# Hybrid gated-delta and retention layers with seven-product block projections

A Trainium2 kernel in Tile, and a series of changes to it. Each change is traced through the code, then its result is given.

The kernel runs a gated delta layer over four blocks of 512 tokens, then a retention layer of four heads over the same blocks, with 64 sample tokens handled beside the first retention block. Projections are matmuls on high and low float32r halves in three passes. From block `FIRST7` on, `quad` and `vquad` use a seven-product block scheme, with weights formed by `wstream` and by `prep`, which stores the combined V weights in `wh_d`. `_Pipe` decides in which order the generators trace their instructions. The tile framework adds the semaphores and passes each tag's slots from tile to tile in the order of first writes.

## The inputs

The reference program's inputs, by name, type and shape:

~~~text
x_prompt: float32 [1, 2048, 1024]
x_sample: float32 [8, 8, 1024]
state_gdn_ssm: float32 [1, 8, 8, 128, 128]
state_gdn_conv: float32 [1, 8, 3, 3072]
state_ret: float32 [1, 8, 4, 256, 512]
norm_w: float32 [2, 1024]
w_in_a: float32 [1, 1024, 4112]
conv_w_a: float32 [1, 4, 3072]
a_log_a: float32 [1, 8]
dt_bias_a: float32 [1, 8]
onorm_a: float32 [1, 128]
w_out_a: float32 [1, 1024, 1024]
w_in_b: float32 [1, 1024, 6144]
onorm_b: float32 [1, 4, 512]
w_out_b: float32 [1, 2048, 1024]
final_norm_w: float32 [1024]
~~~

## The kernel

This version passes the check below. Parts that the changes do not touch are left out, as marked.

~~~python
import math
from contextlib import ExitStack, contextmanager
import numpy as np
import concourse.bass as bass
import concourse.tile as tile
from concourse import mybir
from concourse._compat import with_exitstack
F32 = mybir.dt.float32
F32R = mybir.dt.float32r
AF = mybir.ActivationFunctionType
ALU = mybir.AluOpType
SEQ = 2048
D = 1024
NS = 64
AH = 8
BH = 4
EPS = 1e-6
TB = 512
PAST = 16384.0
_OUTS = lambda S: [
    ("yT", (D, S + NS)),
    ("ssm_p", (AH, 128, 128)),
# ... lines 23 to 28 left out
class _Pipe:
    def __init__(self, tc):
        self.tc = tc
        self.t = 0.0
        self.tasks = []
    def add(self, gen, prio, deps=(), lat=0.0, hp=0):
        k = _Task(gen, prio, [d for d in deps if d is not None and not d.done], self.t + lat, hp)
        self.tasks.append(k)
        return k
    def _runnable(self):
        return [k for k in self.tasks if all(d.done for d in k.deps)]
# ... lines 40 to 49 left out
    def pump(self):
        while True:
            c = [k for k in self._runnable() if k.ready <= self.t]
            if not c:
                return
            self._step(min(c, key=lambda k: (k.prio, k.ready)))
    def wait(self, *ks):
        for k in ks:
            while k is not None and not k.done:
                self.pump()
                if not k.done:
                    self.t = max(self.t, min(x.ready for x in self._runnable()))
    def drain(self):
        while self.tasks:
            self.wait(self.tasks[0])
class _Layer:
    pb = None
class _Task:
    def __init__(self, gen, prio, deps, ready, hp):
        self.gen, self.prio, self.deps, self.ready, self.hp, self.done = gen, prio, deps, ready, hp, False
@with_exitstack
def tile_hybrid(ctx: ExitStack, tc: tile.TileContext, a: dict, S: int):
    nc = tc.nc
    V, ACT, PL = nc.vector, nc.scalar, nc.gpsimd
    NB = S // TB
    SBO = 2
    XC = TB + NS
    pipe = _Pipe(tc)
    def mm(out, lhsT, rhs, start=True, stop=True):
        ins = nc.tensor.matmul(out, lhsT, rhs, start=start, stop=stop)
        n = rhs.free_size()
        pipe.t += (max(0.455 * n, 107.0) if rhs.dtype == F32R else max(1.667 * n, 110.0)) / 1000.0
        if PIN:
            tc.keep_in_program_order(ins)
        return ins
    def tr(out, x):
        p = x.shape[0]
        ins = nc.tensor.transpose(out, x, ident[:p, :p])
        pipe.t += 0.11
        if PIN:
            tc.keep_in_program_order(ins)
    cst = ctx.enter_context(tc.tile_pool(name="cst", bufs=1))
    sb = ctx.enter_context(tc.tile_pool(name="sb", bufs=1))
    dr = ctx.enter_context(tc.tile_pool(name="dr", bufs=1, space=bass.MemoryType.DRAM))
    ab = ctx.enter_context(tc.tile_pool(name="ab", bufs=1))
    ps = ctx.enter_context(tc.tile_pool(name="ps", bufs=1, space=bass.MemoryType.PSUM))
    def pp(name):
        return ps.tile([128, 512], F32, tag="pp", bufs=3, name=name)
    def pf(name):
        return ps.tile([128, 512], F32, tag="f", bufs=2, name=name)
    def pc(name):
        return ps.tile([128, 512], F32, tag="c", bufs=1, name=name)
    def po(name):
        return ps.tile([128, 512], F32, tag="o", bufs=2, name=name)
    def until(task):
        while task is not None and not task.done:
            yield 0.3
    v3 = lambda t, b: t.rearrange("p (a b) -> p a b", b=b)
    blk = lambda t: t.rearrange("p (g s) -> p g s", s=32)[:, :, 0:8]
    oct_ = lambda t: t.rearrange("p (g s) -> p g s", s=8)
    x1p_d = dr.tile([D, S + NS], F32, name="x1p_d")
    x1_d = dr.tile([D, S + NS], F32, name="x1_d")
    x2_d = dr.tile([D, S + NS], F32, name="x2_d")
    sr_d = dr.tile([BH, 128, 1024], F32, name="sr_d")
    wh_d = [dr.tile([8, 128, 1024], F32, name=f"wh_d{h}") for h in range(BH)]
    def const(name, shape, src, pool=cst):
        t = pool.tile(list(shape), F32, name=name)
        nc.sync.dma_start(t, src)
        return t
    mhalf = cst.tile([128, 8], F32, name="mhalf")
    phalf = cst.tile([128, 8], F32, name="phalf")
    PL.memset(mhalf, -0.5)
    ACT.activation(phalf, mhalf, AF.Copy, scale=-1.0)
    pre0 = []
    for k in range(2):
        t = ab.tile([128, 4, XC], F32, tag=f"OG{k}", name=f"x0{k}")
# ... lines 126 to 135 left out
    ssB = cst.tile([128, NB, 4], F32, name="ssB")
    ssBs = cst.tile([64, 1], F32, name="ssBs")
    wn, xn_, wp = [0, 2], [0, 3, 0], [None]
    B = _Layer()
    def xst(name, wide=True):
        if not wide and xn_[1] == 6:
            k = xn_[2] % 5
            xn_[2] += 1
            if k >= 3:
                return B.pb.tile([128, TB], F32, tag=f"p{k - 3}", name=name)
        else:
            k = xn_[0] % min(xn_[1], 3 if B.pb else 4)
            xn_[0] += 1
        return (pa if k == 3 else sb).tile([128, XC], F32, tag=f"xst{k}", name=name)
    def wtile():
        k = wn[0] % wn[1]
        wn[0] += 1
        return (wp[0] if k == 2 else sb).tile([128, 2, 1024], F32R, tag=f"w{k}", name="w")
    def wload(src):
        raw = sb.tile([128, 1024], F32, tag="wraw", bufs=2, name="wraw")
        w = wtile()
        nc.sync.dma_start(raw, src)
        ACT.copy(w[:, 0, :], raw)
        V.tensor_tensor(w[:, 1, :], raw, w[:, 0, :].bitcast(F32), op=ALU.subtract)
        return w
    def wload_ba():
        raw = sb.tile([128, 1024], F32, tag="wraw", bufs=2, name="wraw")
        w = wtile()
        r3, w3 = v3(raw[:, :512], 64), v3(w[:, 0, :], 128)
        nc.sync.dma_start(raw[:, :512], a["w_ba"])
        ACT.copy(w3[:, :, :64], r3)
        V.tensor_tensor(w3[:, :, 64:], r3, w3[:, :, :64].bitcast(F32), op=ALU.subtract)
        return w
    def split(hi, lo, x):
        ACT.copy(hi, x)
        V.tensor_tensor(lo, x, hi.bitcast(F32), op=ALU.subtract)
    PASSES = ((0, 0), (0, 1), (1, 0))
    def passes(w, k, ba):
        if ba:
            c = 128 * k
            both, hi = (w[:, 0, c : c + 128], 0, 128), (w[:, 0, c : c + 64], 1, 64)
            return (both, hi) if k == 0 else (hi, both)
        return [(w[:, wl, k * 128 : (k + 1) * 128], xl, 128) for wl, xl in PASSES]
    def proj(wk, xk, nk, width, second=pp):
        ss = [(0, width)] if width <= 512 else [(0, width // 2), (width // 2, width)]
        pst = [pp("pp"), second("pp")][: len(ss)]
        for k in range(nk):
            for i, (wl, xl) in enumerate(PASSES):
                for (s, e), p in zip(ss, pst):
                    mm(p[:, : e - s], wk(k, wl), xk(k, xl)[:, s:e],
                       start=(k == 0 and i == 0), stop=(k == nk - 1 and i == 2))
            if k < nk - 1:
                pipe.pump()
        return [(p, s, e) for (s, e), p in zip(ss, pst)]
    def colproj2(ws, xk, width, ba=False):
        h = width // 2
        if width <= 512:
# ... lines 193 to 195 left out
        for k in range(8):
            for j, (w, out) in enumerate(zip(ws, pst)):
                ks = passes(w, k, ba and j == 0)
                for i, (wk, xl, m) in enumerate(ks):
# ... lines 200 to 204 left out
        return pst
    def colproj(src, xk, width, second=pp):
        w = wload(src)
        return proj(lambda k, wl: w[:, wl, k * 128 : (k + 1) * 128], xk, 8, width, second)
    def pieces(pst, lo, hi):
        out = []
        for p, s, e in pst:
            l, h = max(s, lo), min(e, hi)
            if l < h:
                out.append((p[:, l - s : h - s], l - lo, h - lo))
        return out
    def rstd_of(ms, out, rows, n):
        V.tensor_scalar(ms, ms, 1.0 / D, EPS, op0=ALU.mult, op1=ALU.add)
        PL.tensor_tensor(out, ms, mhalf[:rows, :n], op=ALU.pow)
    def bcast_rstd(r, rs, name):
        rb = sb.tile([128, XC], F32, tag="rb", name=name)
# ... lines 221 to 229 left out
    def build_xn(src, n, layer, rb, width, pre=None):
        xn = []
        for k in range(8):
# ... lines 233 to 239 left out
            t = sb.tile([128, XC], F32, tag="tmp", bufs=2, name="xt")
            V.scalar_tensor_tensor(t[:, :width], xs[:, :width], nw[:, layer, k : k + 1], rb[:, :width],
                                   op0=ALU.mult, op1=ALU.mult)
            if k % 2 == 0:
                xp = sb.tile([128, 2, 2, XC], F32R, tag=f"xn{k // 2}", name=f"xn{k // 2}")
# ... lines 245 to 251 left out
    pa = sa.enter_context(tc.tile_pool(name="pa", bufs=1))
    dA = ctx.enter_context(tc.tile_pool(name="dA", bufs=2, space=bass.MemoryType.DRAM))
# ... lines 254 to 266 left out
    tail = pa.tile([128, 24, 3], F32, name="tail")
    PL.memset(tail, 0.0)
    CS = dr.tile([24, 128, NS], F32, name="CS")
    ZS = pa.tile([128, AH, NS], F32, name="ZS")
    Sst = []
    for g in range(4):
        s = pa.tile([128, 2, 128], F32, name=f"Sst{g}")
        Sst.append(s)
    stA = [None, None]
    def stats_A(n, cs):
        if cs[0] == 0:
            stA[0] = sb.tile([128, 8], F32, tag="ss", bufs=2, name="ss")
            stA[1] = sb.tile([128, 8], F32, tag="rr", bufs=2, name="rr")
        ss, rr = stA
        for c in cs:
            xt = sb.tile([128, 1024], F32, tag="wraw", bufs=2, name="xnat")
# ... lines 283 to 287 left out
    def stats_0(pre):
        acc = sb.tile([128, XC], F32, tag="rb", name="acc0")
# ... lines 290 to 292 left out
        ss = sb.tile([128, 8], F32, tag="ss", bufs=2, name="ss")
        rr = sb.tile([128, 8], F32, tag="rr", bufs=2, name="rr")
# ... lines 295 to 302 left out
    def gates(ba, nq, samp, out):
        N8 = nq * 8
        def sm(name, keep=False):
            tag = ("s_" if samp and keep else "g_") + name
            return pa.tile([128, 4, 8], F32, tag=tag, bufs=1 if samp or not keep else 2, name=name)[:, :nq, :]
# ... lines 308 to 313 left out
        gt = pa.tile([128, 4, 40], F32, tag="gt", name="gt")[:, :nq, :]
# ... lines 315 to 351 left out
        gr = pa.tile([32, 128], F32, tag="gr", name="gr")
        V.tensor_copy(gr[:N8], gtp[:N8, :128])
        Gd = dA.tile([4, 8, 128], F32, tag="Gds" if samp else "Gd", name="Gd")
# ... lines 355 to 358 left out
    def front_k(x, gt, nq, hsl, samp):
        nh = hsl.stop - hsl.start
        QK = x.QK
        u8 = lambda t: v3(t, nh)
        Gb = ab.tile([128, 8, 128], F32, tag="gd", bufs=2, name="Gb")
        for q in range(nq):
            nc.sync.dma_start(Gb[:, q * nh : (q + 1) * nh, :], gt["Gd"][q, hsl].partition_broadcast(128))
        dec = ab.tile([128, 8, 128], F32, tag="gd", bufs=2, name="dec")
        x.Kd = Kd = pa.tile([128, 8, 128], F32, tag="Kd", bufs=2, name="Kd")
        n2 = pa.tile([128, 8], F32, tag="n2", bufs=2, name="n2")
# ... lines 369 to 378 left out
        rc = pa.tile([128, 8], F32, tag="rc", bufs=2, name="rc")
        V.reciprocal(rc, n2)
        Bv = pa.tile([128, 8], F32, tag="Bv", bufs=2, name="Bv")
        V.tensor_tensor(u8(Bv), gt["beta"][:, :, hsl], u8(rc), op=ALU.mult)
        nk = pa.tile([128, 8], F32, tag="nk", bufs=2, name="nk")
        PL.tensor_tensor(nk, n2, phalf, op=ALU.pow)
        kds = pa.tile([128, 8], F32, tag="kds", bufs=2, name="kds")
        V.tensor_tensor(u8(kds), gt["ks"][:, :, hsl], u8(Bv), op=ALU.mult)
        X = ab.tile([128, 8, 128], F32, tag="X", bufs=2, name="X")
# ... lines 388 to 402 left out
        if samp:
            x.el = pa.tile([128, 8, 4], F32, tag="el", name="el")
            V.tensor_copy(x.el.unsqueeze(3), Gb.rearrange("p u (g s) -> p u g s", s=32)[:, :, :, 7:8])
        x.X, x.dec, x.Gb, x.nk, x.kds = X, dec, Gb, nk, kds
    def front_x(x, samp):
        X = x.X
        sl = dA.tile([4, 8, 32, 32], F32, tag="sl", name="sl")
# ... lines 410 to 412 left out
        LP = ab.tile([128, 32, 32], F32, tag="LP", name="LP")
        VP = pa.tile([128, 32, 8], F32, tag="VP", name="VP")
# ... lines 415 to 418 left out
        for m in range(nst):
            n = nst - m
            ncol = m // 4 + 1
            tm = pa.tile([128, 256], F32, tag="tm", name="tm")
# ... lines 423 to 427 left out
        XP = v3(pa.tile([128, 256], F32, tag="tm", name="XP"), 32)
        ACT.copy(XP, VP.rearrange("p r c -> p c r"))
        sx = dA.tile([32, 8, 4, 32], F32, tag="sx", name="sx")
# ... lines 431 to 439 left out
        VD = pa.tile([128, 8, 64], F32, tag="VD", name="VD")
# ... lines 441 to 473 left out
    def front_q(x):
        QK, dec, Gb, kds = x.QK, x.dec, x.Gb, x.kds
        Am = pa.tile([128, 8, 128], F32, tag="Am", name="Am")
        Kd = x.Kd
        eq = pa.tile([128, 8], F32, tag="eq", bufs=2, name="eq")
# ... lines 479 to 496 left out
    def front_v(x, VTq):
        vn = pa.tile([128, 8, 128], F32, tag="vn", name="vn")
# ... lines 499 to 510 left out
    def post(gen):
        posts.append(pipe.add(gen, 1, [posts[-1]]))
    def gdn_on(o, u0, x):
        ss = pa.tile([128, 2], F32, tag="oss", bufs=2, name="oss")
        on = pa.tile([128, 2, 128], F32, tag="on", bufs=2, name="on")
        for j in range(2):
            ACT.activation(on[:, j, :], o[:, j, :], AF.Square, scale=128.0 ** -0.5, accum_out=ss[:, j : j + 1])
        so = pa.tile([128, 2], F32, tag="so", bufs=2, name="so")
# ... lines 519 to 522 left out
    def gdn_post(on, fin, z=None):
        yield LAT_O
        yield from until(z)
        oT = v3(pf("oT"), 128)
        for j in range(2):
            tr(oT[:, j, :], on[:, j, :])
        fin(oT)
    def chain(n, g, x, gt, OG):
        eGl = gt["eGl"]
        hsl = slice(2 * g, 2 * g + 2)
        S_ = Sst[g]
        QK, X, Am, Kd, vn = x.QK, x.X, x.Am, x.Kd, x.vn
        for c in range(4):
# ... lines 536 to 541 left out
            else:
                for hh in range(2):
                    mm(ks[:, hh, :], QK[:, u0 + hh, 0, :], S_[:, hh, :])
                cy = pa.tile([128, 2, 128], F32, tag="cy", name="cy")
# ... lines 546 to 556 left out
            y = pa.tile([128, 2, 128], F32, tag="y", name="y")
# ... lines 558 to 569 left out
            def fin(oT, c=c):
                og = pa.tile([128, 2, 128], F32, tag="og", bufs=2, name="og")
                tk = slice(c * 128, (c + 1) * 128)
                V.scalar_tensor_tensor(og, oT[:, 0:2], onA[:, 0:1], x.Z[:, :, tk], op0=ALU.mult, op1=ALU.mult)
                split(OG[:, :, 0, tk], OG[:, :, 1, tk], og)
# ... lines 575 to 579 left out
    def sample_cs(ct):
        cs = pa.tile([128, 4, NS], F32, tag="cp", bufs=2, name="cs")
        nc.sync.dma_start(cs, CS[ct : ct + 4].rearrange("c p t -> p c t"))
        return cs
    def sample_qkv(s, x):
        QK = ring(x).rearrange("p a b c -> p (a b c)")[:, :2048].rearrange("p (u t d) -> p u t d", u=8, t=2)
        PL.memset(QK, 0.0)
        for t in range(2):
            cs = sample_cs(8 * (1 - t) + 4 * s)
            for u in range(8):
                tok = slice(32 * (u // 4), 32 * (u // 4) + 32)
                PL.tensor_copy(blk(QK[:, u, t, :]), oct_(cs[:, u % 4, tok]))
        x.QK = QK
    def sample_v(s, q):
        VT = pa.tile([128, TB], F32, tag="acc", bufs=2, name="VTs")
        VT = v3(VT, 128)
        PL.memset(VT, 0.0)
        cs = sample_cs(16 + 4 * s)
        for u in range(4):
            PL.tensor_copy(blk(VT[:, u, :]), oct_(cs[:, u, 32 * q : 32 * q + 32]))
        return lambda u: VT[:, u, :]
    def chain_s(s, x):
        QK, X, Am, Kd, vn = x.QK, x.X, x.Am, x.Kd, x.vn
        for up in range(4):
# ... lines 604 to 624 left out
            cy = pa.tile([128, 2, 128], F32, tag="cy", name="cy")
# ... lines 626 to 632 left out
            y = pa.tile([128, 2, 128], F32, tag="y", name="y")
# ... lines 634 to 639 left out
            for j in range(2):
                st = S4[j]
                ye = pa.tile([128, TB], F32, tag="acc", bufs=2, name="ye")
# ... lines 643 to 651 left out
            def fin(oT, u0=u0, tok=tok):
                for j in range(2):
                    h = 4 * s + (u0 + j) % 4
                    V.scalar_tensor_tensor(oct_(ZS[:, h, tok]), blk(oT[:, j, :]), onA[:, 0:1],
                                           oct_(ZS[:, h, tok]), op0=ALU.mult, op1=ALU.mult)
            post(gdn_post(on, fin))
    def conv_tile(pst, ct, dst, samp):
        acc = pa.tile([128, TB], F32, tag="acc", bufs=2, name="acc")
# ... lines 660 to 671 left out
        p = pa.tile([128, 3 + TB], F32, tag="cp", bufs=2, name="cp")
# ... lines 673 to 680 left out
        if samp:
            (ap, _, _), = pieces(pst, TB, XC)
            q = pa.tile([128, 8, 11], F32, tag="cps", name="cps")
# ... lines 684 to 686 left out
            as_ = pa.tile([128, 8, 8], F32, tag="as", bufs=2, name="as_")
# ... lines 688 to 693 left out
    def outproj_A(n, r, OG):
        width = XC if n == SBO else TB
        acc = sb.tile([128, XC], F32, tag="rb", name="ssacc") if r == 1 else None
# ... lines 697 to 722 left out
    def sqsum(acc, x, k):
        if k == 0:
            ACT.activation(acc, x, AF.Square)
        else:
            t = sb.tile([128, XC], F32, tag="tmp", bufs=2, name="sqt")
            t = t[:, : acc.shape[1]]
            ACT.activation(t, x, AF.Square)
            V.tensor_tensor(acc, acc, t, op=ALU.add)
    def colsum(acc, n, samp):
        p = pf("csum")
        for c in range(4):
            mm(p[:, c : c + 1], acc[:, c * 128 : (c + 1) * 128], ones[:, 0:1])
        V.tensor_copy(ssB[:, n, :], p[:, 0:4])
        if samp:
            mm(p[:64, 4:5], acc[:, TB:XC], ones[:, 0:1])
            V.tensor_copy(ssBs, p[:64, 4:5])
        yield 0.0
# ... lines 740 to 743 left out
    def add_front(x, gt, nq, hsl, samp):
        x.fk = pipe.add(front_k(x, gt, nq, hsl, samp), 3, [x.g, last["fq"]], LAT_E, hp=HP_K)
        x.fx = pipe.add(front_x(x, samp), 2, [x.fk, last["fx"]], hp=HP_X)
        last["fx"] = x.fx
    def add_fq(x):
        x.fq = pipe.add(front_q(x), 4, [x.fk, last["ch"]], LAT_E, hp=HP_Q)
        last["fq"] = x.fq
# ... lines 751 to 753 left out
    def flush_A(keep):
        while len(pend) > keep:
            pn, pr, pair = pend.pop(0)
            for x in pair:
                pipe.wait(x.ch)
                pipe.wait(x.lp)
            outproj_A(pn, pr, [x.OG for x in pair])
            for x in pair:
                x.free = True
    def ring(x):
# ... lines 764 to 774 left out
        return pool.tile([128, 2, 2, XC], F32 if x.samp else F32R, tag=f"OG{k}", name=f"OG{k}")
    def z_proj(x, samp):
# ... lines 777 to 780 left out
        x.Z = pa.tile([128, 2, TB], F32, tag="Z", name="Z")
# ... lines 782 to 791 left out
    for n in range(NB):
# ... lines 793 to 801 left out
        ba = sb.tile([128, XC], F32, tag="tmp", bufs=2, name="ba")
# ... lines 803 to 806 left out
        if samp:
            bas = pa.tile([128, 256], F32, tag="tm", name="bas").rearrange("p (q g s) -> p q g s", q=2, s=32)[:104]
# ... lines 809 to 813 left out
        for g in range(4):
# ... lines 815 to 823 left out
            x.QK = ab.tile([128, 8, 2, 128], F32, tag="QK", bufs=2, name="QK")
# ... lines 825 to 840 left out
            VT = pa.tile([128, 2, TB], F32, tag="VT", name="VT")
# ... lines 842 to 872 left out
    def finish_A():
        wn[:], xn_[:2] = [0, 2], [0, 2]
        flush_A(0)
        pipe.drain()
        nc.sync.dma_start(a["conv_p"].rearrange("c p j -> p c j"), tail)
        sa.close()
    gam = a["gam"]
    def open_B():
        finish_A()
        pb = ctx.enter_context(tc.tile_pool(name="pb", bufs=1))
        B.pb = wp[0] = pb
        wn[1] = 3
        B.rsc = const("rsc", (128, 4, 3), a["rsc"], pb)
        B.kms = const("kms", (128, 4, 5), a["kms"], pb)
    onB = const("onB", (128, 4, 4), a["onorm_b"])
    def rope(pair, c, sn, outs, lo, hi, v=lambda t: t):
        for (p0, s, e), (p1, _, _) in zip(pieces(pair[0], lo, hi), pieces(pair[1], lo, hi)):
            rope_to(p0, p1, c[:, s:e], sn[:, s:e], [out(s, e) for out in outs], v)
    def rope_to(p0, p1, c, sn, outs, v=lambda t: t):
        n = c.shape[1]
        for out, (f0, f1), op in ((outs[0], (c, sn), ALU.subtract), (outs[1], (sn, c), ALU.add)):
            t = [sb.tile([128, XC], F32, tag="tmp", bufs=2, name="rt")[:, :n] for _ in range(2)]
            V.tensor_tensor(t[0], p0, f0, op=ALU.mult)
            V.tensor_tensor(t[1], p1, f1, op=ALU.mult)
            V.tensor_tensor(out, v(t[0]), v(t[1]), op=op)
    def rope_in(x, c, sn):
        t = [sb.tile([128, XC], F32, tag="tmp", bufs=2, name="rt")[:, :TB] for _ in range(2)]
        V.tensor_tensor(t[0], x[:, 0], c, op=ALU.mult)
        V.tensor_tensor(t[1], x[:, 1], sn, op=ALU.mult)
        V.tensor_tensor(x[:, 0], x[:, 0], sn, op=ALU.mult)
        V.tensor_tensor(x[:, 1], x[:, 1], c, op=ALU.mult)
        V.tensor_tensor(x[:, 1], x[:, 1], x[:, 0], op=ALU.add)
        V.tensor_tensor(x[:, 0], t[0], t[1], op=ALU.subtract)
    def quads(h):
        qkg = lambda t: [a["w_qkg"][t + i] for i in range(2)]
        out = [(qkg(16 + 4 * h), False), (qkg(18 + 4 * h), False), (qkg(2 * h), False), (qkg(8 + 2 * h), False)]
        return out + [([a["w_v"][h, kp + 2 * i] for i in range(2)], True) for kp in range(2)]
    def quarters(src, vkind):
        if vkind:
            q = [[v3(src[j], 512)[:, :, 256 * i : 256 * i + 256] for i in range(2)] for j in range(2)]
            return q[0][0], q[1][0], q[0][1], q[1][1]
        return [src[j][:, 512 * i : 512 * i + 512] for j in range(2) for i in range(2)]
    def halves_of(src, vkind, u):
        if vkind:
            return [src[j][:, 512 * u + 256 * i : 512 * u + 256 * i + 256] for i in range(2) for j in range(2)]
        return [src[j][:, 512 * i + 256 * u : 512 * i + 256 * u + 256] for j in range(2) for i in range(2)]
    @contextmanager
    def behind():
        traced = nc.cur_bb.bb.instructions
        with ExitStack() as st:
            for e in (ACT, V):
                st.enter_context(tc.issue_after(next(i for i in reversed(traced) if i.engine == e.engine)))
            yield
    def prep(u):
        pb = B.pb
        tag = ("ta", "tb")[u]
        for h, t in ((h, t) for h in range(BH) for t in (4, 5)):
            src, vkind = quads(h)[t]
            R = pb.tile([128, 4, 256], F32R, tag=tag, bufs=2, name="Rw")
            Sm = pb.tile([128, 4, 256], F32, tag=tag, bufs=2, name="Sm")
            A11, A12, A21, A22 = (R[:, i, :].bitcast(F32) for i in range(4))
            for x, y in zip((A11, A12, A21, A22), halves_of(src, vkind, u)):
                nc.sync.dma_start(x, y)
            yield 10.0
            PL.tensor_tensor(Sm[:, 0], A21, A22, op=ALU.add)
            PL.tensor_tensor(Sm[:, 1], Sm[:, 0], A11, op=ALU.subtract)
            PL.tensor_tensor(Sm[:, 2], A11, A21, op=ALU.subtract)
            PL.tensor_tensor(Sm[:, 3], A12, Sm[:, 1], op=ALU.subtract)
            yield 10.0
            with behind():
                ACT.copy(R, Sm)
                V.tensor_tensor(Sm.bitcast(F32R), Sm, R.bitcast(F32), op=ALU.subtract)
            yield 8.0
            out = wh_d[h][4 * t - 16 : 4 * t - 12].rearrange("x p (l v c) -> p x l v c", l=2, v=2)[:, :, :, u, :]
            nc.sync.dma_start(out[:, :, 0], R.bitcast(F32))
            nc.sync.dma_start(out[:, :, 1], Sm)
            yield 8.0
    def wstream(h):
        q = quads(h)
        jobs = []
        for ts in ([0], [1], [2], [3], [4, 5]):
            for x in (0, 4, 5, 1, 6, 7, 3):
                jobs += [(t, x) for t in ts]
        live = {}
        def ready(t):
            r = [sb.tile([128, 1024], F32, tag="wraw", bufs=2, name="wraw") for _ in range(2)]
            for x, y in zip(r, q[t][0]):
                nc.sync.dma_start(x, y)
            P = [B.pb.tile([128, 512], F32, tag=x, name="P") for x in ("p2", "raws")]
            A11, A12, A21, A22 = quarters(r, False)
            PL.tensor_tensor(P[0], A21, A22, op=ALU.add)
            PL.tensor_tensor(P[1], P[0], A11, op=ALU.subtract)
            PL.tensor_tensor(A21, A11, A21, op=ALU.subtract)
            live[t] = {0: A11, 4: P[0], 5: P[1], 1: A12, 6: A21, 7: P[0], 3: A22}
        ready(0)
        for i in range(0, len(jobs), 2):
            w, raw = wtile(), None
            for j, (t, x) in enumerate(jobs[i : i + 2]):
                o = w[:, j, :]
                src, vkind = q[t]
                if not vkind:
                    split(o[:, :512], o[:, 512:], live[t][x])
                    if x == 4:
                        PL.tensor_tensor(live[t][7], live[t][1], live[t][5], op=ALU.subtract)
                    if x == 3 and t < 3:
                        ready(t + 1)
                elif x < 4:
                    if raw is None:
                        raw = sb.tile([128, 1024], F32, tag="wraw", bufs=2, name="wraw")
                    d = raw[:, 512 * j : 512 * j + 512]
                    nc.sync.dma_start(v3(d, 256), quarters(src, True)[x])
                    split(o[:, :512], o[:, 512:], d)
                else:
                    nc.sync.dma_start(o.bitcast(F32), wh_d[h][4 * t - 16 + x - 4])
            for j in range(2):
                yield v3(w[:, j, :], 512)
    def build_halves(n, rb):
        pb = B.pb
        xs_, ts = [None] * 8, [None] * 8
        xn = [None] * 8
        for p in range(4):
            xp = [sb.tile([128, 2, 2, XC], F32R, tag=f"xn{p}", name=f"xn{p}")]
            for j in range(2):
                xn[2 * p + j] = xp[0][:, j]
        T2, T3, N4 = ([pb.tile([128, 2, 2, 256], F32R, tag=t, bufs=2, name=t) for _ in range(2)]
                      for t in ("ta", "tb", "tc"))
        T2, T3, N4 = ([t[kt // 2][:, kt % 2] for kt in range(4)] for t in (T2, T3, N4))
        l, r = slice(0, 256), slice(256, 512)
        for kt in range(4):
            xs, t = [], []
            for k in (kt, kt + 4):
                x = xst("xs")
                nc.sync.dma_start(x[:, :TB], x1_d[k * 128 : (k + 1) * 128, n * TB : (n + 1) * TB])
                y = sb.tile([128, XC], F32, tag="tmp", bufs=2, name="xt")
                V.scalar_tensor_tensor(y[:, :TB], x[:, :TB], nw[:, 1, k : k + 1], rb[:, :TB],
                                       op0=ALU.mult, op1=ALU.mult)
                xs.append(x)
                t.append(y)
            lo_, hi_ = xn[kt], xn[kt + 4]
            split(lo_[:, 0, l], lo_[:, 1, l], t[0][:, l])
            split(hi_[:, 0, :TB], hi_[:, 1, :TB], t[1][:, :TB])
            V.tensor_tensor(xs[0][:, l], t[0][:, r], t[0][:, l], op=ALU.subtract)
            V.tensor_tensor(xs[0][:, r], t[1][:, r], xs[0][:, l], op=ALU.subtract)
            V.tensor_tensor(xs[1][:, l], t[1][:, r], t[0][:, r], op=ALU.subtract)
            V.tensor_tensor(xs[1][:, r], t[1][:, l], xs[0][:, r], op=ALU.subtract)
            split(lo_[:, 0, r], lo_[:, 1, r], xs[0][:, l])
            split(T2[kt][:, 0], T2[kt][:, 1], xs[0][:, r])
            split(T3[kt][:, 0], T3[kt][:, 1], xs[1][:, l])
            split(N4[kt][:, 0], N4[kt][:, 1], xs[1][:, r])
        return dict(
            b11=lambda kt, xl: xn[kt][:, xl, l], t1=lambda kt, xl: xn[kt][:, xl, r],
            b21=lambda kt, xl: xn[kt + 4][:, xl, l], b22=lambda kt, xl: xn[kt + 4][:, xl, r],
            t2=lambda kt, xl: T2[kt][:, xl], t3=lambda kt, xl: T3[kt][:, xl], n4=lambda kt, xl: N4[kt][:, xl])
    def seven(product, c):
        add = lambda e, out, x, y: e.tensor_tensor(out, x, y, op=ALU.add)
        ACT.copy(c[0][0], product("b11"))
        ACT.copy(c[1][1], product("t1"))
        add(V, c[0][1], product("t2"), c[0][0])
        add(V, c[0][0], product("b21"), c[0][0])
        add(V, c[1][0], product("t3"), c[0][1])
        add(PL, c[0][1], c[0][1], c[1][1])
        add(PL, c[1][1], c[1][0], c[1][1])
        add(V, c[0][1], product("b22"), c[0][1])
        add(V, c[1][0], product("n4"), c[1][0])
    def quad(ws, xo, out):
        def product(x):
            w, bank = next(ws), pp("sq")[:, :256]
            for kt in range(4):
                for i, (wl, xl) in enumerate(PASSES):
                    mm(bank, w[:, wl, kt * 128 : (kt + 1) * 128], xo[x](kt, xl),
                       start=(kt == 0 and i == 0), stop=(kt == 3 and i == 2))
                if kt % 2:
                    pipe.pump()
            return bank
        seven(product, [[out[:, i, 256 * j : 256 * j + 256] for j in range(2)] for i in range(2)])
    def vquad(ws, xo, Vt):
        def product(x):
            ww, bank = [next(ws), next(ws)], pp("sv")
            for kt in range(4):
                w = ww[kt // 2]
                for i, (wl, xl) in enumerate(PASSES):
                    for c in range(2):
                        mm(bank[:, c * 256 : (c + 1) * 256], xo[x](kt, xl)[:, c * 128 : (c + 1) * 128],
                           w[:, wl, (kt % 2) * 256 : (kt % 2 + 1) * 256],
                           start=(kt == 0 and i == 0 and c == 0), stop=(kt == 3 and i == 2 and c == 1))
                pipe.pump()
            return v3(bank, 256)
        seven(product, [[Vt[:, 2 * j : 2 * j + 2, 256 * i : 256 * i + 256] for j in range(2)] for i in range(2)])
    def ret_on(o, h, col):
        pb = B.pb
        ss = pb.tile([128, 1], F32, tag="oss", bufs=2, name="oss")
        on = pb.tile([128, 512], F32, tag="on", name="on")
        ACT.activation(on, o, AF.Square, scale=512.0 ** -0.5, accum_out=ss)
        so = pb.tile([128, 1], F32, tag="so", bufs=2, name="so")
        PL.tensor_tensor(so, ss, B.rsc[:, h, col : col + 1], op=ALU.add)
        PL.tensor_tensor(so, so, mhalf[:, :1], op=ALU.pow)
        ACT.activation(on, o, AF.Copy, scale=so)
        return on
    def ret_post(on, fin):
        yield LAT_O
        oT = v3(pf("oT"), 128)
        for d in range(4):
            tr(oT[:, d, :], on[:, d * 128 : (d + 1) * 128])
        fin(oT)
    def ret_prompt(n, h, QR, KR, Vt, GT, OG, S_):
        pb = B.pb
        gC = float(gam[h] ** 128)
        rmask = pb.tile([128, 128], F32, tag="rmk", bufs=1, name="rmk")
        nc.sync.dma_start(rmask, a["rmask"][:, h, :])
        for c in range(4):
            tk = slice(c * 128, (c + 1) * 128)
            first = n == 0 and c == 0
            kT = pf("kT")
            for k in range(2):
                tr(kT[:, k * 128 : (k + 1) * 128], KR[:, k, tk])
            Kt = pb.tile([128, 2, 256], F32R, tag="Kt", name="Kt")
            ACT.activation(Kt[:, 0, :], kT[:, :256], AF.Copy, scale=B.rsc[:, h, 1:2])
            V.scalar_tensor_tensor(Kt[:, 1, :], kT[:, :256], B.rsc[:, h, 1:2], Kt[:, 0, :].bitcast(F32),
                                   op0=ALU.mult, op1=ALU.subtract)
            ap = pc("ap")[:, :128]
            for k in range(2):
                mm(ap, KR[:, k, tk], QR[:, k, tk], start=(k == 0), stop=(k == 1))
            A = pb.tile([128, 128], F32, tag="A", name="A")
            Ah = pb.tile([128, 2, 128], F32R, tag="Ah", name="Ah")
            V.tensor_tensor(A, ap, rmask, op=ALU.mult)
            split(Ah[:, 0], Ah[:, 1], A)
            if not first:
                Qc = pb.tile([128, 2, 2, 128], F32R, tag="Qc", name="Qc")
                split(Qc[:, 0], Qc[:, 1], QR[:, :, tk])
                Sc = [pb.tile([128, 2, 512], F32R, tag=t, name="Sc") for t in ("Vsh", "st")]
                for k in range(2):
                    split(Sc[k][:, 0], Sc[k][:, 1], S_[:, k])
            Vh = pb.tile([128, 2, 512], F32R, tag="Vh", name="Vh")
            split(Vh[:, 0], Vh[:, 1], Vt[:, c])
            yield LAT_R
            o = po("o")
            if not first:
                for k in range(2):
                    for i, (ql, sl) in enumerate(PASSES):
                        mm(o, Qc[:, ql, k], Sc[k][:, sl], start=(k == 0 and i == 0), stop=False)
            for i, (al, vl) in enumerate(PASSES):
                mm(o, Ah[:, al], Vh[:, vl], start=(first and i == 0), stop=(i == 2))
            yield from until(posts[-1])
            on = ret_on(o, h, 0)
            for k in range(2):
                p = po("p") if k == 0 else pf("p")
                for i, (al, vl) in enumerate(PASSES):
                    mm(p, Kt[:, al, k * 128 : (k + 1) * 128], Vh[:, vl], start=(i == 0), stop=(i == 2))
                if first:
                    V.tensor_copy(S_[:, k], p)
                else:
                    V.scalar_tensor_tensor(S_[:, k], S_[:, k], gC, p, op0=ALU.mult, op1=ALU.add)
            def fin(oT, tk=tk):
                og = sb.tile([128, XC], F32, tag="tmp", bufs=2, name="og")
                og = v3(og[:, :TB], 128)
                V.tensor_tensor(og, oT, GT[:, :, tk], op=ALU.mult)
                for d in range(2):
                    split(OG[d][:, :, 0, tk], OG[d][:, :, 1, tk], og[:, 2 * d : 2 * d + 2, :])
            post(ret_post(on, fin))
            yield 1.0
        if n == NB - 1:
            nc.sync.dma_start(a["ret_p"][h].rearrange("(k p) v -> p k v", p=128), S_)
        else:
            nc.sync.dma_start(sr_d[h], S_.rearrange("p k v -> p (k v)"))
    def ret_sample(h, QRs, KRs, vraw, GTs, OG):
# ... lines 1138 to 1142 left out
        V3 = pb.tile([128, 2, 512], F32R, tag="Vsh", name="V3")
        r3s = pb.tile([128, 2, 512], F32, tag="st", name="r3")
# ... lines 1145 to 1158 left out
        As = sb.tile([128, XC], F32, tag="tmp", bufs=2, name="As")[:, :256]
        V.tensor_tensor(As, ap, rms, op=ALU.mult)
        Ash = pb.tile([128, 256], F32R, tag="Ah", name="Ash")
        ACT.copy(Ash, As)
        V.tensor_tensor(Ash[64:128], As[64:128], Ash[64:128].bitcast(F32), op=ALU.subtract)
        K3 = pb.tile([128, 2, 256], F32R, tag="p2", name="K3")
        kd = B.kms[:, h, 4:5]
        ACT.activation(K3, v3(kT, 256), AF.Copy, scale=kd)
        V.scalar_tensor_tensor(K3[64:128], v3(kT, 256)[64:128], kd[64:128], K3[64:128].bitcast(F32),
                               op0=ALU.mult, op1=ALU.subtract)
        loads, st2 = [], [None]
        ring = 5 if h == 3 else 6
        def load(i):
# ... lines 1172 to 1174 left out
            if j < 2 or h < 3:
                if j % 2 == 0:
                    tag, bufs = ("st", 1) if j < 2 else ("tc", 2)
                    st2[0] = pb.tile([128, 2, 512], F32, tag=tag, bufs=bufs, name="st")
# ... lines 1179 to 1187 left out
        for half in range(2):
            o = po("os")
            mm(o, Ash[:, half * 128 : (half + 1) * 128], V3[:, half], start=True, stop=False)
            for k in range(2):
                yield LAT_ST
                i0 = 8 * half + 4 * k
                t = pipe.t
                def query(b4):
                    r = slice(32 * b4, 32 * b4 + 32)
                    return mm(o[r], QRs[:, k, half * 128 + 32 * b4 : half * 128 + 32 * b4 + 32], loads[i0 + b4],
                              start=False, stop=(k == 1))
                last_in = query(3)
                with tc.issue_after(last_in.ins):
# ... lines 1201 to 1203 left out
                for b4 in range(4):
                    i = i0 + b4
                    st = loads[i]
                    Kt = pb.tile([128, 128], F32R, tag=("Kt", "Qc")[b4 % 2], name="Kts")
# ... lines 1208 to 1218 left out
            def fin(oT, half=half):
                og = pb.tile([128, 4, 32], F32, tag="A", name="ogs")
                V.tensor_tensor(og.rearrange("p d (g t) -> p d g t", t=8),
                                oT.rearrange("p d (g s) -> p d g s", s=32)[:, :, :, 0:8],
                                GTs[:, :, 32 * half : 32 * half + 32].rearrange("p d (g t) -> p d g t", t=8),
                                op=ALU.mult)
                cs = slice(TB + 32 * half, TB + 32 * half + 32)
                for d in range(2):
                    split(OG[d][:, :, 0, cs], OG[d][:, :, 1, cs], og[:, 2 * d : 2 * d + 2, :])
            post(ret_post(on, fin))
    def outproj_B(n, h, OG, width, acc):
        src = x1_d if h == 0 else x2_d
        for cp in range(4):
            w = wload(a["w_out_b"][h, cp])
            for ci in range(2):
# ... lines 1234 to 1237 left out
                xs = xst("xr", width > TB)
                nc.sync.dma_start(xs[:, :TB], src[rows, n * TB : (n + 1) * TB])
                if width > TB:
                    nc.sync.dma_start(xs[:, TB:], src[rows, S : S + NS])
                for p, s, e in pst:
                    V.tensor_tensor(xs[:, s:e], xs[:, s:e], p[:, : e - s], op=ALU.add)
                nc.sync.dma_start(x2_d[rows, n * TB : (n + 1) * TB], xs[:, :TB])
                if width > TB:
                    nc.sync.dma_start(x2_d[rows, S : S + NS], xs[:, TB:])
                if acc is not None:
                    sqsum(acc[:, :width], xs[:, :width], ct)
                pipe.pump()
    def final(n, acc, samp):
        p = pf("csum")
        ss = sb.tile([128, 8], F32, tag="ss", bufs=2, name="ss")
        rr = sb.tile([128, 8], F32, tag="rr", bufs=2, name="rr")
# ... lines 1254 to 1275 left out
    def ret_rb(n):
        ss = sb.tile([128, 8], F32, tag="ss", bufs=2, name="ss")
        rr = sb.tile([128, 8], F32, tag="rr", bufs=2, name="rr")
# ... lines 1279 to 1286 left out
    css = cst.tile([128, 2, NS], F32, name="css")
# ... lines 1288 to 1291 left out
    def flush_B():
        (pn, ph, pOG, pw, ptask) = pendB.pop(0)
        pipe.wait(ptask)
        pipe.wait(posts[-1])
        acc = sb.tile([128, XC], F32, tag="rb", name="facc") if ph == 3 else None
        outproj_B(pn, ph, pOG, pw, acc)
        if ph == 3:
            pipe.add(final(pn, acc, pn == 0), 2, lat=2.0)
    def rows_of(kind):
        return [(lambda s, e, j=j: (QRs[:, j].rearrange("p (b s) -> p b s", s=32)[:, :, 0:8] if kind == 0 else
                                    KRs[:, j].rearrange("p (a r t) -> p a r t", r=4, t=32))) for j in range(2)]
# ... lines 1303 to 1306 left out
    for n in range(NB):
        for h in range(4):
# ... lines 1309 to 1314 left out
            GT = ab.tile([128, 4, TB], F32, tag="QK", bufs=2, name="GT")
            if start:
                xn_[:2] = [0, 2]
                stash = sb.tile([128, XC], F32, tag="xst2", name="stash")
                GTs = v3(stash[:, :256], NS)
                raws = stash[:, 256:512].rearrange("p (k j t) -> p k j t", k=2, j=2)
            elif samp:
                GTs = pb.tile([128, 4, NS], F32, tag="GTs", bufs=2, name="GTs")
                raws = pb.tile([128, 2, 2, NS], F32, tag="raws", name="raws")
            if n:
                S_ = pb.tile([128, 2, 512], F32, tag="Sr", bufs=2, name="Sr")
# ... lines 1326 to 1348 left out
            for kind in range(2):
# ... lines 1350 to 1358 left out
                if h == 0 and kind == 0:
                    cs = ab.tile([128, 2, TB], F32, tag="LP", name="cs")
                    nc.sync.dma_start(cs, a["rope"][:, :, n * TB : (n + 1) * TB])
                dst = ab.tile([128, 2, TB], F32, tag=("X", "gd")[kind], bufs=2, name=("QR", "KR")[kind])
                if kind == 0:
                    QR = dst
                else:
                    KR = dst
# ... lines 1367 to 1375 left out
            if start:
                open_B()
                pb = B.pb
                Gs, GTs = GTs, pb.tile([128, 4, NS], F32, tag="GTs", bufs=2, name="GTs")
# ... lines 1380 to 1386 left out
            if samp:
                pipe.wait(posts[-1])
                QRs = pb.tile([128, 2, 256], F32, tag="p0", name="QRs")
                KRs = pb.tile([128, 2, 256], F32, tag="p1", name="KRs")
                PL.memset(QRs, 0.0)
                for kind in range(2):
                    rope_to(raws[:, kind, 0], raws[:, kind, 1], css[:, 0], css[:, 1],
                            [f(0, NS) for f in rows_of(kind)], form_of(kind))
                xn_[1] = 3
            Vt = pb.tile([128, 4, 512], F32, tag="Vt", name="Vt")
            if n >= FIRST7:
                vquad(ws, xo, Vt)
            else:
                if n == 0:
                    S_ = pb.tile([128, 2, 512], F32, tag="Sr", bufs=2, name="Sr")
# ... lines 1402 to 1419 left out
                for c in range(4):
                    ACT.copy(Vt[:, c], pv[c])
                if samp:
                    vraw = pb.tile([128, 512], F32, tag="p2", name="vraw")[:64]
                    ACT.copy(vraw, pvs[:64])
            if h == 3 and n + 1 < NB:
                if n + 1 < FIRST7:
                    xn = build_xn(x1_d, n + 1, 1, rb, TB)
                else:
                    pipe.wait(*ptask)
                    xo = build_halves(n + 1, rb)
            end = n == NB - 1 and h == 3
            if pendB and not end:
                flush_B()
            if end:
                OG = [sb.tile([128, 2, 2, XC], F32R, tag=f"xn{k}", name=f"OG{k}") for k in range(2)]
            else:
                OG = [ab.tile([128, 2, 2, XC], F32R, tag=f"OG{k}", name=f"OG{k}") for k in range(2)]
# ... lines 1438 to 1444 left out
PIN = False
FIRST7 = 1
LAT_E = 4.0
LAT_SUB = 51.0
LAT_K = 5.5
LAT_T = 0.8
LAT_Q = 0.7
LAT_SUBS = 20.0
LAT_M = 1.8
LAT_C = 2.0
LAT_O = 4.3
HP_C = 0
HP_X = 0
HP_Q = 0
HP_K = 0
LAT_ST = 2.0
LAT_R = 4.2
def _consts(S):
# ... lines 1463 to 1483 left out
    gam = np.exp(lg)
    rmask = np.zeros((128, 4, 128), f)
    rsc = np.zeros((128, 4, 3), f)
    kms = np.zeros((128, 4, 5), f)
# ... lines 1488 to 1491 left out
    for h in range(4):
        rmask[:, h] = np.where(up, np.exp(-lg[h] * (i[:, None] + 1.0)) / 16.0, 0.0)
        rsc[:, h, 0] = EPS * np.exp(-2.0 * lg[h] * (i + 1.0))
        rsc[:, h, 1] = np.exp(lg[h] * (127.0 - i)) / 16.0
# ... lines 1496 to 1504 left out
    pos = np.concatenate([np.arange(S, dtype=f), np.tile(f(PAST) + np.arange(8, dtype=f), 8)])
# ... lines 1506 to 1508 left out
def kernel(**inputs):
    import concourse.bacc as _bacc
    from concourse.bass_utils import run_bass_kernel_spmd as _run
    S = SEQ
# ... lines 1513 to 1545 left out
    for k, v in arrays.items():
        v = np.ascontiguousarray(v)
        feed["in_" + k] = v
        aps[k] = nc.dram_tensor("in_" + k, v.shape, mybir.dt.from_np(v.dtype), kind="ExternalInput").ap()
    for k, shape in _OUTS(S):
        aps[k] = nc.dram_tensor("out_" + k, shape, F32, kind="ExternalOutput").ap()
# ... lines 1552 to 1568 left out
~~~

## The check

Each version is built for the chip and then run in the instruction-level simulator with its race detector on. The run must end, and the outputs must be finite and agree with the reference within bounds. A version can fail by a data race (a PSUM bank conflict among them), a semaphore race, a deadlock, NaN or inf, wrong values, a read of memory that it has not written, or a refusal by the build. The simulator fills memory that was never written with NaN and refuses most reads of bytes that still belong to an earlier tile. Tile gives a tile its slot at its first write; tiles of one tag take their slots in the order in which the code first writes them, while other ready work may be reordered; a deadlock over slots is found when the kernel is built.

## Change 1, to the kernel above

~~~diff
--- before.py
+++ after.py
@@ -111,7 +111,7 @@
     x1_d = dr.tile([D, S + NS], F32, name="x1_d")
     x2_d = dr.tile([D, S + NS], F32, name="x2_d")
     sr_d = dr.tile([BH, 128, 1024], F32, name="sr_d")
-    wh_d = [dr.tile([8, 128, 1024], F32, name=f"wh_d{h}") for h in range(BH)]
+    wh_d = [dr.tile([24, 128, 1024], F32, name=f"wh_d{h}") for h in range(BH)]
     def const(name, shape, src, pool=cst):
         t = pool.tile(list(shape), F32, name=name)
         nc.sync.dma_start(t, src)
@@ -951,7 +951,7 @@
         q = quads(h)
         jobs = []
         for ts in ([0], [1], [2], [3], [4, 5]):
-            for x in (0, 4, 5, 1, 6, 7, 3):
+            for x in (0, 1, 4, 5, 6, 7, 3):
                 jobs += [(t, x) for t in ts]
         live = {}
         def ready(t):
@@ -1025,10 +1025,10 @@
             t2=lambda kt, xl: T2[kt][:, xl], t3=lambda kt, xl: T3[kt][:, xl], n4=lambda kt, xl: N4[kt][:, xl])
     def seven(product, c):
         add = lambda e, out, x, y: e.tensor_tensor(out, x, y, op=ALU.add)
-        ACT.copy(c[0][0], product("b11"))
+        ACT.copy(c[1][0], product("b11"))
+        add(V, c[0][0], product("b21"), c[1][0])
         ACT.copy(c[1][1], product("t1"))
-        add(V, c[0][1], product("t2"), c[0][0])
-        add(V, c[0][0], product("b21"), c[0][0])
+        add(V, c[0][1], product("t2"), c[1][0])
         add(V, c[1][0], product("t3"), c[0][1])
         add(PL, c[0][1], c[0][1], c[1][1])
         add(PL, c[1][1], c[1][0], c[1][1])
~~~

The change grows each `wh_d` tile to 24 blocks, moves job 1 ahead of jobs 4 and 5 in `wstream`, and reorders `seven` so that `b11` is kept in `c[1][0]`. Two things are to be checked: whether each weight that `wstream` yields meets its own operand in `seven` for both `quad` and `vquad`, and whether `c[1][0]` keeps the `b11` product until its last reader has run.

`jobs` now runs 0, 1, 4, 5, 6, 7, 3, and `seven` asks for `b11`, `b21`, `t1`, `t2`, `t3`, `b22`, `n4`. Position by position A11 meets `b11`, A12 meets `b21`, and weights 4, 5, 6, 7 and 3 keep `t1`, `t2`, `t3`, `b22` and `n4`. The four quads take 28 jobs. The other 14 come as (4, x), (5, x), and `vquad` calls `next(ws)` twice per product, so both share one x. `live[t][7]` is still formed at `x == 4`, after `split` has read `P[0]`, from A12 and `P[1]`, both ready since `ready(t)`. Each weight meets its operand.

ACT copies `b11` into `c[1][0]`. Two V adds read it: the one with `b21` into `c[0][0]` and the one with `t2` into `c[0][1]`. Its next writer is the V add with `t3`, traced after both, so the recorded write-after-read holds it back. In `quad` that region is `out[:, 1, 0:256]`, in `vquad` `Vt[:, 0:2, 256:512]`; neither overlaps `c[0][0]`. The four block sums are unchanged.

Verdict: it passes the check.

Result: the version passed the check.

## Change 2, on top of change 1

~~~diff
--- before.py
+++ after.py
@@ -111,7 +111,7 @@
     x1_d = dr.tile([D, S + NS], F32, name="x1_d")
     x2_d = dr.tile([D, S + NS], F32, name="x2_d")
     sr_d = dr.tile([BH, 128, 1024], F32, name="sr_d")
-    wh_d = [dr.tile([24, 128, 1024], F32, name=f"wh_d{h}") for h in range(BH)]
+    wh_d = [dr.tile([8, 128, 1024], F32, name=f"wh_d{h}") for h in range(BH)]
     def const(name, shape, src, pool=cst):
         t = pool.tile(list(shape), F32, name=name)
         nc.sync.dma_start(t, src)
@@ -139,7 +139,7 @@
     B = _Layer()
     def xst(name, wide=True):
         if not wide and xn_[1] == 6:
-            k = xn_[2] % 5
+            k = xn_[2] % 6
             xn_[2] += 1
             if k >= 3:
                 return B.pb.tile([128, TB], F32, tag=f"p{k - 3}", name=name)
~~~

The change returns each `wh_d` tile to 8 blocks and lengthens the narrow rotation of `xst` from five positions to six, which brings in tag `p2`. Two things are to be checked: whether the `xst` tiles in `p2` and `P[0]` of `wstream` can take turns in that one slot without a wait cycle, and whether every `wh_d` index in `prep` and `wstream` stays below 8.

An `xs` tile of `outproj_B` is first written by its load, and its last accesses, the store to `x2_d` and `sqsum`, are traced in the same `ci` pass. `P[0]` is first written in `ready(t)`, split at `x == 4`, overwritten there with weight 7, and last read by the split at `x == 7`; `ready(t + 1)` comes one job later, at `x == 3`. For t = 3 that last read is job 26 of 42, counted from 0. `vquad` takes the jobs from 28 on, and `flush_B` follows it. So among these tiles every access of one is traced before the first write of the next, each wait on `p2` points backwards in the code, and no circle can form. Both shapes take 2048 bytes per partition, so the slot does not grow.

`prep` writes `wh_d[h][4 * t - 16 : 4 * t - 12]` for t in (4, 5), blocks 0 to 7. `wstream` reads `4 * t - 16 + x - 4` only for V sources, with t of 4 or 5 and x of 4 to 7, again 0 to 7. Eight blocks suffice.

Verdict: it passes the check.

Result: the version passed the check.

## Change 3, to the kernel above

~~~diff
--- before.py
+++ after.py
@@ -958,12 +958,12 @@
             r = [sb.tile([128, 1024], F32, tag="wraw", bufs=2, name="wraw") for _ in range(2)]
             for x, y in zip(r, q[t][0]):
                 nc.sync.dma_start(x, y)
-            P = [B.pb.tile([128, 512], F32, tag=x, name="P") for x in ("p2", "raws")]
+            P = ab.tile([128, 2, 512], F32, tag="LP", name="LP")
             A11, A12, A21, A22 = quarters(r, False)
-            PL.tensor_tensor(P[0], A21, A22, op=ALU.add)
-            PL.tensor_tensor(P[1], P[0], A11, op=ALU.subtract)
+            PL.tensor_tensor(P[:, 0], A21, A22, op=ALU.add)
+            PL.tensor_tensor(P[:, 1], P[:, 0], A11, op=ALU.subtract)
             PL.tensor_tensor(A21, A11, A21, op=ALU.subtract)
-            live[t] = {0: A11, 4: P[0], 5: P[1], 1: A12, 6: A21, 7: P[0], 3: A22}
+            live[t] = {0: A11, 4: P[:, 0], 5: P[:, 1], 1: A12, 6: A21, 7: P[:, 0], 3: A22}
         ready(0)
         for i in range(0, len(jobs), 2):
             w, raw = wtile(), None
@@ -1077,7 +1077,7 @@
     def ret_prompt(n, h, QR, KR, Vt, GT, OG, S_):
         pb = B.pb
         gC = float(gam[h] ** 128)
-        rmask = pb.tile([128, 128], F32, tag="rmk", bufs=1, name="rmk")
+        rmask = pb.tile([128, 128], F32, tag="rmk", bufs=2, name="rmk")
         nc.sync.dma_start(rmask, a["rmask"][:, h, :])
         for c in range(4):
             tk = slice(c * 128, (c + 1) * 128)
@@ -1217,7 +1217,7 @@
             yield from until(posts[-1])
             on = ret_on(o, h, 2)
             def fin(oT, half=half):
-                og = pb.tile([128, 4, 32], F32, tag="A", name="ogs")
+                og = pb.tile([128, 4, 32], F32, tag="ogs", name="ogs")
                 V.tensor_tensor(og.rearrange("p d (g t) -> p d g t", t=8),
                                 oT.rearrange("p d (g s) -> p d g s", s=32)[:, :, :, 0:8],
                                 GTs[:, :, 32 * half : 32 * half + 32].rearrange("p d (g t) -> p d g t", t=8),
~~~

The change moves the two scratch halves of `ready` into one tile of tag `LP`, gives `rmk` two buffers, and gives `ogs` a tag of its own. Two things are to be checked: whether the single `LP` slot can pass between `P` and `cs` without either waiting on work that needs the other, and whether the pools still fit in SBUF with the resized tags.

`LP` in pool `ab` has one slot. Block 1 is the first to use `wstream`, since `FIRST7` is 1. At head 0, `cs` is loaded before `dst`, hence before the quad that fills `QR` (t = 2). `ready(3)` is called at `x == 3` of t = 2, the seventh weight of that quad. The first writes in `LP` are therefore `P` for t = 0, 1 and 2, then `cs`, then `P` for t = 3. `cs` is made only under `h == 0 and kind == 0`, so it must also rotate `KR` and serve heads 1 to 3.

The circle closes: `PL.tensor_tensor(P[:, 0], A21, A22, op=ALU.add)` waits for `cs` to leave `LP`; `cs` stays until `KR` is rotated; `KR` needs the products of t = 3; their weight 4 is that `P[:, 0]`. Both `wraw` slots stay with `r` of `ready(3)`, so the V loads stall behind it.

Space is not the fault. `rmk` and `ogs` add 512 bytes each, `raws` falls from 2048 to 1024, and `LP` stays at 4096. The build stops in a deadlock.

Verdict: it deadlocks.

Result: the version deadlocked.

~~~text
DeadlockException: Deadlock detected!
Tile rmk_25821 (needed by I-25822, InstDMACopy from kernel.py::1081) is waiting for a slot of tag 'rmk' (without tag= or offset=, a tile's tag is its name) of pool 'pb' (bufs=2); all of that tag's slots are held by rmk_23387, rmk_24640.
Tile wraw_22810 (needed by I-22811, InstDMACopy from kernel.py::983) is waiting for a slot of tag 'wraw' (without tag= or offset=, a tile's tag is its name) of pool 'sb' (bufs=2); all of that tag's slots are held by wraw_22525, wraw_22526.
Tile w_22843 (needed by I-22844, InstDMACopy from kernel.py::986) is waiting for a slot of tag 'w2' of pool 'pb' (bufs=1); all of that tag's slots are held by w_22664.
[cut]
~~~

## Change 4, to the kernel above

~~~diff
--- before.py
+++ after.py
@@ -139,7 +139,7 @@
     B = _Layer()
     def xst(name, wide=True):
         if not wide and xn_[1] == 6:
-            k = xn_[2] % 5
+            k = xn_[2] % 6
             xn_[2] += 1
             if k >= 3:
                 return B.pb.tile([128, TB], F32, tag=f"p{k - 3}", name=name)
~~~

The change lengthens the narrow rotation of `xst` from five positions to six, so that every sixth tile is taken from tag `p2`. Two things are to be checked: whether `P[0]` of `wstream` and the `xst` tiles can alternate in the `p2` slot without a wait cycle, and whether `vraw` and `K3` have had their last reads before an `xst` tile takes `p2`.

Per head, `wstream` makes four `P[0]` tiles. Each is split at `x == 4`, rewritten there as weight 7, and split for the last time at `x == 7`, the sixth of seven jobs; `ready(t + 1)` follows at the seventh, `x == 3`. For t = 3 the last read is job 26 from 0, ahead of the V jobs 28 to 41, and `flush_B` stands after `vquad`. An `xs` tile there is loaded, summed, stored and, where `acc` exists, passed to `sqsum` inside one `ci` pass. In the mixed sequence each tile's accesses are traced before the next first write, so every wait for `p2` points to earlier code and cannot return.

`vraw` is made in the `else` arm of `if n >= FIRST7`, and `K3` in `ret_sample`, so both belong to block 0. A narrow tile needs `width > TB` to be false, thus a later block. `flush_B` pops heads in order and calls `pipe.wait(ptask)` before `outproj_B`, so block 0's tasks are fully traced by then. With one buffer, the slot passes on only after those reads finish.

Verdict: it passes the check.

Result: the version passed the check.
